# A change to a kernel

A Trainium2 kernel in Tile. Each change is traced through the code before it is run; then its result is given, and at the end why.

## The inputs

From the reference program:

~~~python
D_MODEL = 1024
BATCH = 1
SEQ = 512
DEPTH = 2
CHUNK = 64
Q_BLOCK = 128
N_MIXERS = 2
SB_HEADS = 16
SB_HEAD_DIM = D_MODEL // SB_HEADS
DIFF_HEADS = 8
DIFF_HEAD_DIM = D_MODEL // (2 * DIFF_HEADS)
DIFF_V_DIM = 2 * DIFF_HEAD_DIM
ROPE_THETA = 500000.0
ROT_DIM = DIFF_HEAD_DIM // 4
D_FF = -(-8 * D_MODEL // (3 * 256)) * 256
EPS = 1e-6
NEG_INF = -1e30
N_SB = (DEPTH + 1) // 2
N_DIFF = DEPTH // 2
kernel_name = 'hybrid_stickbreak_diffattn_swiglu'
_drawn_inputs = setup_inputs
def setup_inputs(seed: int = 0) -> dict:
    key = jax.random.key(seed)
    ks = jax.random.split(key, 16)
    f32 = jnp.float32
    d_attn = 3 * D_MODEL
    def normal(k, shape, scale):
        return jax.random.normal(k, shape, dtype=f32) * scale
    def gain(k, shape):
        return 1.0 + 0.02 * jax.random.normal(k, shape, dtype=f32)
    x = jax.random.normal(ks[0], (BATCH, SEQ, D_MODEL), dtype=f32)
    start = jax.random.randint(ks[1], (BATCH, 1), 0, 4096, dtype=jnp.int32)
    positions = start + jnp.arange(SEQ, dtype=jnp.int32)[None, :]
    return {
        'x': x,
        'positions': positions,
        'attn_norm': gain(ks[2], (DEPTH, D_MODEL)),
        'w_in': normal(ks[3], (DEPTH, D_MODEL, d_attn), D_MODEL ** -0.5),
        'w_out': normal(ks[4], (DEPTH, D_MODEL, D_MODEL), D_MODEL ** -0.5),
        'q_norm': gain(ks[5], (N_DIFF, DIFF_HEAD_DIM)),
        'k_norm': gain(ks[6], (N_DIFF, DIFF_HEAD_DIM)),
        'lambda_q1': normal(ks[7], (N_DIFF, DIFF_HEAD_DIM), 0.1),
        'lambda_k1': normal(ks[8], (N_DIFF, DIFF_HEAD_DIM), 0.1),
        'lambda_q2': normal(ks[9], (N_DIFF, DIFF_HEAD_DIM), 0.1),
        'lambda_k2': normal(ks[10], (N_DIFF, DIFF_HEAD_DIM), 0.1),
        'sub_norm': gain(ks[11], (N_DIFF, DIFF_V_DIM)),
        'ffn_norm': gain(ks[12], (DEPTH, D_MODEL)),
        'w_gate': normal(ks[13], (DEPTH, D_MODEL, D_FF), D_MODEL ** -0.5),
        'w_up': normal(ks[14], (DEPTH, D_MODEL, D_FF), D_MODEL ** -0.5),
        'w_down': normal(ks[15], (DEPTH, D_FF, D_MODEL), D_FF ** -0.5),
    }
def setup_inputs(seed=0):
    import zlib
    import numpy as np
    out = dict(_drawn_inputs(seed))
    spreads = {}
    factors = {'q_norm': 5.429,
     'k_norm': 5.455,
     'lambda_k1': 24.984,
     'lambda_q2': 28.878,
     'lambda_k2': 42.193,
     'sub_norm': 24.566,
     'ffn_norm': 2.99,
     'lambda_q1': 8.0}
    for name, (base, spread) in spreads.items():
        noise = np.random.default_rng([zlib.crc32(name.encode()), seed]).standard_normal(out[name].shape)
        drawn = base * np.exp(spread * noise) if base else spread * noise
        out[name] = __import__('jax').numpy.asarray(drawn.astype(out[name].dtype))
    for name, factor in factors.items():
        out[name] = (out[name] * factor).astype(out[name].dtype)
    return out
~~~

## The kernel

This version passes the check below.

~~~python
import math
from contextlib import ExitStack
import concourse.bass as bass
import concourse.tile as tile
from concourse import mybir
from concourse.masks import make_identity
from concourse._compat import with_exitstack
F32 = mybir.dt.float32
F32R = mybir.dt.float32r
BF16 = mybir.dt.bfloat16
I32 = mybir.dt.int32
AF = mybir.ActivationFunctionType
ALU = mybir.AluOpType
AX = mybir.AxisListType
PSUM = bass.MemoryType.PSUM
P = 128
S = 512
D = 1024
DFF = 2816
KT = D // P
TT = S // P
EPS = 1e-6
NEG = -1e30
LAM_INIT = 0.8 - 0.6 * math.exp(-0.3)
ROPE_THETA = 500000.0
ROT = 16
RSQRT_MAGIC = float(0x5F3759DF)
TCK = dict(schedule_with_timeline_sim=True)
HP = 28
THIRDS = ((0, 8), (8, 8), (16, 6))
TWO_PI_A = 6.28125
TWO_PI_B = 2029.0 / 2.0**20
TWO_PI_C = 2.0 * math.pi - TWO_PI_A - TWO_PI_B
@with_exitstack
def trunk(
    ctx: ExitStack,
    tc: tile.TileContext,
    xT: bass.AP,
    pos: bass.AP,
    g_attn: bass.AP,
    g_ffn: bass.AP,
    wqk0: bass.AP,
    wv0: bass.AP,
    wqk1: bass.AP,
    wv1: bass.AP,
    wo: bass.AP,
    wgu: bass.AP,
    wd0: bass.AP,
    wd1: bass.AP,
    wd2: bass.AP,
    q_norm: bass.AP,
    k_norm: bass.AP,
    lq1: bass.AP,
    lk1: bass.AP,
    lq2: bass.AP,
    lk2: bass.AP,
    sub_norm: bass.AP,
    outT: bass.AP,
):
    nc = tc.nc
    V, A, G, T = nc.vector, nc.scalar, nc.gpsimd, nc.tensor
    const = ctx.enter_context(tc.tile_pool(name="const", bufs=1))
    xp = ctx.enter_context(tc.tile_pool(name="xp", bufs=1))
    hp = ctx.enter_context(tc.tile_pool(name="hp", bufs=HP))
    wp = ctx.enter_context(tc.tile_pool(name="wp", bufs=3))
    tmp = ctx.enter_context(tc.tile_pool(name="tmp", bufs=4))
    sm = ctx.enter_context(tc.tile_pool(name="sm", bufs=4))
    mm = ctx.enter_context(tc.tile_pool(name="mm", bufs=2, space=PSUM))
    x = [xp.tile([P, S], F32, name=f"x{i}") for i in range(KT)]
    ga = const.tile([P, 2 * KT], F32, name="ga")
    gf = const.tile([P, 2 * KT], F32, name="gf")
    nc.scalar.dma_start(out=ga, in_=g_attn)
    nc.sync.dma_start(out=x[0], in_=xT[0])
    ident = const.tile([P, P], F32, name="ident")
    make_identity(nc, ident)
    identb = const.tile([P, P], BF16, name="identb")
    V.tensor_copy(identb, ident)
    ones = const.tile([P, P], F32, name="ones")
    V.memset(ones, 1.0)
    mask_sb = const.tile([P, P], BF16, name="mask_sb")
    V.memset(mask_sb, 0.0)
    G.affine_select(
        out=mask_sb,
        in_=mask_sb,
        pattern=[[-1, P]],
        compare_op=ALU.is_gt,
        fill=NEG,
        base=0,
        channel_multiplier=1,
    )
    mask_ch = const.tile([P, P], BF16, name="mask_ch")
    V.memset(mask_ch, 0.0)
    V.memset(mask_ch[0:64, 64:128], NEG)
    def wload(ap, cols=1024, eng=V):
        raw = wp.tile([P, 1024], F32, tag="raw", name="wraw")
        hi = wp.tile([P, 1024], F32R, tag="hi", name="whi")
        lo = wp.tile([P, 1024], F32R, tag="lo", name="wlo")
        nc.sync.dma_start(out=raw[:, :cols], in_=ap)
        A.activation(hi[:, :cols], raw[:, :cols], AF.Copy)
        eng.tensor_tensor(
            lo[:, :cols], raw[:, :cols], hi.bitcast(F32)[:, :cols], op=ALU.subtract
        )
        return hi, lo
    turn = [0]
    def wload_mix(ap):
        turn[0] += 1
        return wload(ap, eng=G if turn[0] % 3 == 0 else V)
    def rsqrt(v, n):
        u = sm.tile([P, 16], F32, tag="rs_u", name="rs_u")[:, :n]
        t = sm.tile([P, 16], F32, tag="rs_t", name="rs_t")[:, :n]
        V.tensor_scalar(
            u.bitcast(I32), v.bitcast(I32), -0.5, RSQRT_MAGIC, op0=ALU.mult, op1=ALU.add
        )
        for _ in range(3):
            V.scalar_tensor_tensor(t, u, -0.5, u, op0=ALU.mult, op1=ALU.mult)
            V.tensor_tensor(t, t, v, op=ALU.mult)
            V.scalar_tensor_tensor(u, t, 1.5, u, op0=ALU.add, op1=ALU.mult)
        return u
    class Norm:
        def __init__(self, g, off, want_bc):
            self.g, self.off = g, off
            self.want_bc, self.done = want_bc, False
            self.h = []
            self.s = tmp.tile([P, S], F32, tag="ssum", bufs=1, name="ssum")
        def scaled(self, i):
            gc = self.g[:, self.off + i : self.off + i + 1]
            hi = hp.tile([P, S], F32R, tag="t", name="hhi")
            lo = hp.tile([P, S], F32R, tag="t", name="hlo")
            A.activation(hi, x[i], AF.Copy, scale=gc)
            V.scalar_tensor_tensor(
                lo, x[i], gc, hi.bitcast(F32), op0=ALU.mult, op1=ALU.subtract
            )
            self.h.append((hi, lo))
        def square(self, i, eng=None):
            sq = self.s if i == 0 else tmp.tile([P, S], F32, tag="tmp", name="sq")
            if eng is None:
                A.activation(sq, x[i], AF.Square)
            else:
                eng.tensor_tensor(sq, x[i], x[i], op=ALU.mult)
            if i > 0:
                V.tensor_tensor(self.s, self.s, sq, op=ALU.add)
        def tile_done(self, i):
            self.scaled(i)
            self.square(i)
        def finish(self):
            if self.done:
                return
            self.done = True
            bc = self.want_bc
            ps = mm.tile([P, S], F32, tag="mm", name="ps_ss")
            for t in range(TT):
                T.matmul(
                    ps[:, t : t + 1],
                    self.s[:, t * P : (t + 1) * P],
                    ones[:, 0:1],
                    start=True,
                    stop=True,
                )
            v = sm.tile([P, 16], F32, tag="rs_v", name="rs_v")[:, :TT]
            V.tensor_scalar(v, ps[:, :TT], 1.0 / D, EPS, op0=ALU.mult, op1=ALU.add)
            u = rsqrt(v, TT)
            self.rstd = const.tile([P, TT], F32, tag=f"rstd_{self.off}_{self.g is gf}", name="rstd")
            V.tensor_copy(self.rstd, u)
            if bc:
                dg = tmp.tile([P, S], F32, tag="tmp", name="dg")
                V.tensor_tensor(
                    dg.rearrange("p (t q) -> p t q", t=TT),
                    ident.unsqueeze(1).to_broadcast([P, TT, P]),
                    self.rstd.unsqueeze(2).to_broadcast([P, TT, P]),
                    op=ALU.mult,
                )
                pb = mm.tile([P, S], F32, tag="mm", name="ps_bc")
                T.matmul(pb, ones, dg, start=True, stop=True)
                self.bc = tmp.tile([P, S], F32, tag="rbc", bufs=1, name="rbc")
                A.activation(self.bc, pb, AF.Copy)
    def mm3(ps, lh, rh, first, last):
        T.matmul(ps, lh[0], rh[0], start=first, stop=False)
        T.matmul(ps, lh[0], rh[1], start=False, stop=False)
        T.matmul(ps, lh[1], rh[0], start=False, stop=last)
    def gemm_t(ps, w, h, n=KT):
        for k in range(n):
            c = slice(k * P, (k + 1) * P)
            mm3(ps, (w[0][:, c], w[1][:, c]), h[k], k == 0, k == n - 1)
    def gemm_nat(unit_aps, h, evac, pre=None):
        ws = [wload_mix(ap) for ap in unit_aps]
        for t in range(TT):
            ts_ = slice(t * P, (t + 1) * P)
            ps = mm.tile([P, S], F32, tag="mm", name="ps_nat")[:, :256]
            for k in range(KT):
                w = ws[k // 4]
                c = slice((k % 4) * 256, (k % 4 + 1) * 256)
                mm3(
                    ps,
                    (h[k][0][:, ts_], h[k][1][:, ts_]),
                    (w[0][:, c], w[1][:, c]),
                    k == 0,
                    k == KT - 1,
                )
            if pre is not None and t == 0:
                pre()
            evac(t, ps)
    def out_proj(layer, half, og, hook=None, alt=None):
        for g in range(4):
            w = wload_mix(wo[layer, half, g])
            for mi in range(2):
                m = g * 2 + mi
                if alt is not None and m % 2 == 1:
                    ps = alt.tile([P, S], F32, tag="sc", name="ps_o")
                else:
                    ps = mm.tile([P, S], F32, tag="mm", name="ps_o")
                for kk in range(4):
                    c = slice(kk * 256 + mi * P, kk * 256 + (mi + 1) * P)
                    mm3(ps, (w[0][:, c], w[1][:, c]), og[kk], kk == 0, kk == 3)
                V.tensor_tensor(x[m], x[m], ps, op=ALU.add)
                if hook is not None:
                    hook(m)
    def stack_q(pool, src):
        q2 = pool.tile([P, 2, S], F32R, tag="q2", name="q2")
        for e in range(2):
            r = slice(e * 64, e * 64 + 64)
            o = slice(64 - e * 64, 128 - e * 64)
            A.activation(q2[r, e], src[r], AF.Copy)
            V.tensor_tensor(q2[o, e], src[r], q2.bitcast(F32)[r, e], op=ALU.subtract)
        return q2
    def stack_k(pool, src):
        k2 = pool.tile([P, 2, 2, S], F32R, tag="k2", name="k2")
        for e in range(2):
            r = slice(e * 64, e * 64 + 64)
            o = slice(64 - e * 64, 128 - e * 64)
            A.activation(k2[r, 0, e], src[r], AF.Copy)
            V.tensor_tensor(
                k2[r, 1, e], src[r], k2.bitcast(F32)[r, 0, e], op=ALU.subtract
            )
            G.dma_start(out=k2[o, :, e], in_=k2[r, :, e])
        return k2
    def scores(ps, q2, k2, e, qt, mask):
        n = max(2, qt + 1) * P
        qs = slice(qt * P, (qt + 1) * P)
        T.matmul(ps[:, :n], q2[:, e, qs], k2[:, 0, e, :n], start=True, stop=False)
        T.matmul(ps[:, qs], identb, mask, start=False, stop=False)
        T.matmul(ps[:, :n], q2[:, e, qs], k2[:, 1, e, :n], start=False, stop=True)
    def wt_group(tpp, wts, g, w0, w1):
        tiles = [(0, None)] if g == 0 else [(1, (0, 1)), (2, None)]
        for idx, kts in tiles:
            hi, lo = wts[idx]
            tp = tpp.tile([P, S], F32, tag="tp", name="tp")
            if kts is None:
                kt = 2 * g
                c0, c1 = slice(kt * P, (kt + 1) * P), slice((kt + 1) * P, (kt + 2) * P)
                T.transpose(tp[:, 128:256], w1[:, c1], ident)
                T.transpose(tp[:, 256:384], w0[:, c0], ident)
                T.transpose(tp[:, 384:512], w1[:, c0], ident)
                r = slice(128, 512)
            else:
                for kt in kts:
                    c = slice(kt * P, (kt + 1) * P)
                    T.transpose(tp[:, kt * 256 : kt * 256 + 128], w0[:, c], ident)
                    T.transpose(tp[:, kt * 256 + 128 : kt * 256 + 256], w1[:, c], ident)
                r = slice(0, 512)
            A.activation(hi[:, r], tp[:, r], AF.Copy)
            V.tensor_tensor(lo[:, r], tp[:, r], hi.bitcast(F32)[:, r], op=ALU.subtract)
    def wt_chunks(wts, g):
        out = []
        for kt in range(2 * g + 2):
            if kt // 2 == g:
                hi, lo = wts[0 if g == 0 else 2]
                c = slice(256, 512) if kt % 2 == 0 else slice(0, 256)
            else:
                hi, lo = wts[1]
                c = slice(kt * 256, kt * 256 + 256)
            out.append((kt, hi[:, c], lo[:, c]))
        return out
    def make_wts(pool):
        wts = []
        for i in range(3):
            hi = pool.tile([P, S], F32R, name=f"wt_hi{i}", bufs=1)
            lo = pool.tile([P, S], F32R, name=f"wt_lo{i}", bufs=1)
            if i != 1:
                V.memset(hi.bitcast(F32)[:, 0:128], 0.0)
                V.memset(lo.bitcast(F32)[:, 0:128], 0.0)
            wts.append((hi, lo))
        return wts
    def stick_layer(norm, nxt, first):
        h = norm.h
        with ExitStack() as st:
            vp = st.enter_context(tc.tile_pool(name="vp0", bufs=2))
            sp = st.enter_context(tc.tile_pool(name="sp0", bufs=2))
            at = st.enter_context(tc.tile_pool(name="at0", bufs=2))
            wtp = st.enter_context(tc.tile_pool(name="wt0", bufs=1))
            scp = st.enter_context(tc.tile_pool(name="sc0", bufs=3, space=PSUM))
            tpp = st.enter_context(tc.tile_pool(name="tp0", bufs=2, space=PSUM))
            avp = st.enter_context(tc.tile_pool(name="av0", bufs=1, space=PSUM))
            wts = make_wts(wtp)
            def v_chunk(c):
                v = vp.tile([P, TT, 4, P], F32R, tag="v", name="v0")
                def evac(t, ps):
                    rs = norm.rstd[:, t : t + 1]
                    src = ps.rearrange("p (h d) -> p h d", d=64)
                    A.activation(v[:, t, :, 0:64], src, AF.Copy, scale=rs)
                    V.scalar_tensor_tensor(
                        v[:, t, :, 64:128],
                        src,
                        rs,
                        v.bitcast(F32)[:, t, :, 0:64],
                        op0=ALU.mult,
                        op1=ALU.subtract,
                    )
                gemm_nat([wv0[c, j] for j in range(2)], h, evac, norm.finish)
                return v
            def q_stack(p):
                ps = mm.tile([P, S], F32, tag="mm", name="ps_q")
                gemm_t(ps, first.pop() if first else wload_mix(wqk0[p]), h)
                return stack_q(sp, ps)
            def k_stack(p):
                ps = mm.tile([P, S], F32, tag="mm", name="ps_k")
                gemm_t(ps, wload_mix(wqk0[8 + p]), h)
                t32 = tmp.tile([P, S], F32, tag="tmp", name="k32")
                V.tensor_tensor(t32, ps, norm.bc, op=ALU.mult)
                return stack_k(sp, t32)
            q2 = q_stack(0)
            norm.finish()
            k2 = k_stack(0)
            rp = sm.tile([P, TT], F32, tag="rp", bufs=1, name="rp")
            rn = sm.tile([P, TT], F32, tag="rn", bufs=1, name="rn")
            V.tensor_scalar_mul(rp, norm.rstd, 0.125)
            V.tensor_scalar_mul(rn, norm.rstd, -0.125)
            def weights(q2, k2, e, qt):
                n = (qt + 1) * P
                ps = scp.tile([P, S], F32, tag="sc", name="sc")
                scores(ps, q2, k2, e, qt, mask_sb)
                keep = at.tile([P, S], F32, tag="keep", name="keep")
                w = at.tile([P, S], F32, tag="w", bufs=4, name="w")
                c = slice(qt, qt + 1)
                A.activation(keep[:, :n], ps[:, :n], AF.Sigmoid, scale=rn[:, c])
                A.activation(w[:, :n], ps[:, :n], AF.Sigmoid, scale=rp[:, c])
                qq = at.tile([P, S], F32, tag="qq", name="qq")
                V.tensor_tensor_scan(
                    qq[:, :n][:, ::-1],
                    keep[:, :n][:, ::-1],
                    ones[:, 0:1].to_broadcast([P, n]),
                    1.0,
                    ALU.mult,
                    ALU.mult,
                )
                eng = G if qt % 2 == 1 else V
                eng.tensor_tensor(w[:, : n - 1], w[:, : n - 1], qq[:, 1:n], op=ALU.mult)
                return w
            def attend(hd, g, q2, k2, v, av):
                e = hd % 2
                w0 = weights(q2, k2, e, 2 * g)
                w1 = weights(q2, k2, e, 2 * g + 1)
                wt_group(tpp, wts, g, w0, w1)
                ch = wt_chunks(wts, g)
                o = av[:, g * 256 : g * 256 + 256]
                for i, (kt, hi, lo) in enumerate(ch):
                    l = v[:, kt, hd % 4]
                    T.matmul(o, l, hi, start=i == 0, stop=False)
                    T.matmul(o, l, lo, start=False, stop=i == len(ch) - 1)
            def av_done(e, av, o32):
                r = slice(e * 64, e * 64 + 64)
                t = tmp.tile([P, S], F32, tag="tmp", name="avt")
                A.activation(t[0:64], av[64:128], AF.Copy)
                V.tensor_tensor(o32[r], av[0:64], t[0:64], op=ALU.add)
            v = v_chunk(0)
            og = []
            for p in range(8):
                o32 = at.tile([P, S], F32, tag="o32", name="o32")
                av = avp.tile([P, S], F32, tag="av", name="av")
                attend(2 * p, 0, q2, k2, v, av)
                if p < 7:
                    q2n = q_stack(p + 1)
                attend(2 * p, 1, q2, k2, v, av)
                av_done(0, av, o32)
                if p < 7:
                    k2n = k_stack(p + 1)
                av = avp.tile([P, S], F32, tag="av", name="av")
                attend(2 * p + 1, 0, q2, k2, v, av)
                if p % 2 == 1 and p < 7:
                    vn = v_chunk(p // 2 + 1)
                else:
                    vn = v
                attend(2 * p + 1, 1, q2, k2, v, av)
                av_done(1, av, o32)
                hi = hp.tile([P, S], F32R, tag="t", name="ohi")
                lo = hp.tile([P, S], F32R, tag="t", name="olo")
                A.activation(hi, o32, AF.Copy)
                V.tensor_tensor(lo, o32, hi.bitcast(F32), op=ALU.subtract)
                og.append((hi, lo))
                q2, k2, v = q2n, k2n, vn
                if p == 6:
                    out_proj(0, 0, og[0:4])
            out_proj(0, 1, og[4:8], nxt.tile_done, scp)
    def ffn(layer, norm, hook):
        h = norm.h
        with ExitStack() as st:
            ap_ = st.enter_context(tc.tile_pool(name=f"ffa{layer}", bufs=24))
            ft = st.enter_context(tc.tile_pool(name=f"fft{layer}", bufs=3))
            fm = st.enter_context(tc.tile_pool(name=f"ffm{layer}", bufs=6, space=PSUM))
            for j, (f0, nf) in enumerate(THIRDS):
                a = []
                for f in range(f0, f0 + nf):
                    wg = wload(wgu[layer, 0, f])
                    pg = fm.tile([P, S], F32, tag="fm", name="ps_g")
                    gemm_t(pg, wg, h)
                    wu = wload(wgu[layer, 1, f])
                    pu = fm.tile([P, S], F32, tag="fm", name="ps_u")
                    gemm_t(pu, wu, h)
                    norm.finish()
                    g32 = ft.tile([P, S], F32, tag="g32", name="g32")
                    V.tensor_tensor(g32, pg, norm.bc, op=ALU.mult)
                    A.activation(g32, g32, AF.Silu)
                    u32 = ft.tile([P, S], F32, tag="u32", name="u32")
                    V.tensor_tensor(u32, pu, norm.bc, op=ALU.mult)
                    V.tensor_tensor(u32, u32, g32, op=ALU.mult)
                    hi = ap_.tile([P, S], F32R, tag="a", name="ahi")
                    lo = ap_.tile([P, S], F32R, tag="a", name="alo")
                    A.activation(hi, u32, AF.Copy)
                    V.tensor_tensor(lo, u32, hi.bitcast(F32), op=ALU.subtract)
                    a.append((hi, lo))
                wd = (wd0, wd1, wd2)[j]
                for m in range(KT):
                    w = wload(wd[layer, m], nf * P)
                    ps = fm.tile([P, S], F32, tag="fm", name="ps_d")
                    gemm_t(ps, w, a, nf)
                    V.tensor_tensor(x[m], x[m], ps, op=ALU.add)
                    if j == 2:
                        hook(m)
    cos = const.tile([P, TT, 8], F32, name="cos")
    sin = const.tile([P, TT, 8], F32, name="sin")
    gq = const.tile([P, 64], F32, name="gq")
    gk = const.tile([P, 64], F32, name="gk")
    gs = const.tile([P, 1], F32, name="gs")
    nlam = const.tile([P, 1], F32, name="nlam")
    phi = const.tile([P, 1], F32, name="phi")
    eps_phi = const.tile([P, 1], F32, name="eps_phi")
    thr = const.tile([P, 1], F32, name="thr")
    def setup_diff():
        with tc.tile_pool(name="setup", bufs=1) as sp:
            pi = sp.tile([P, TT], I32, name="pi")
            nc.sync.dma_start(out=pi, in_=pos)
            nc.sync.dma_start(out=gq, in_=q_norm.partition_broadcast(P))
            nc.sync.dma_start(out=gk, in_=k_norm.partition_broadcast(P))
            nc.sync.dma_start(out=gs, in_=sub_norm)
            V.tensor_scalar_mul(gq, gq, 0.125)
            V.tensor_tensor(gq[:, ROT:], gq[:, ROT:], gk[:, ROT:], op=ALU.mult)
            V.tensor_scalar_mul(gs, gs, 1.0 - LAM_INIT)
            es = []
            for i, (a, b) in enumerate(((lq1, lk1), (lq2, lk2))):
                ta = sp.tile([P, 64], F32, name=f"la{i}")
                tb = sp.tile([P, 64], F32, name=f"lb{i}")
                nc.sync.dma_start(out=ta, in_=a.partition_broadcast(P))
                nc.sync.dma_start(out=tb, in_=b.partition_broadcast(P))
                V.tensor_tensor(ta, ta, tb, op=ALU.mult)
                s = sp.tile([P, 1], F32, name=f"ls{i}")
                V.reduce_sum(s, ta, axis=AX.X)
                A.activation(s, s, AF.Exp)
                es.append(s)
            V.tensor_tensor(nlam, es[1], es[0], op=ALU.subtract)
            V.tensor_scalar_add(nlam, nlam, -LAM_INIT)
            V.tensor_scalar_mul(phi, nlam, -1.0)
            V.tensor_tensor(phi, phi, nlam, op=ALU.max)
            V.tensor_scalar_add(phi, phi, 1.0)
            V.reciprocal(phi, phi)
            V.tensor_scalar(eps_phi, phi, phi, EPS, op0=ALU.mult, op1=ALU.mult)
            V.tensor_scalar(thr, phi, 2.0**64, 1.8e19, op0=ALU.mult, op1=ALU.min)
            V.tensor_tensor(thr, thr, thr, op=ALU.mult)
            pf = sp.tile([P, TT], F32, name="pf")
            V.tensor_copy(pf, pi)
            r = sp.tile([P, TT, 8], F32, name="r")
            for j in range(8):
                f = float(
                    __import__("numpy").float32(ROPE_THETA ** (-(2.0 * j) / ROT))
                )
                V.tensor_scalar_mul(r[:, :, j], pf, f)
            k = sp.tile([P, TT, 8], F32, name="k")
            kh = sp.tile([P, TT, 8], F32, name="kh")
            def rnd(out, src, mul, magic):
                V.tensor_scalar(out, src, mul, magic, op0=ALU.mult, op1=ALU.add)
                V.tensor_scalar_add(out, out, -magic)
            def sub(kk, c):
                V.scalar_tensor_tensor(r, kk, -c, r, op0=ALU.mult, op1=ALU.add)
            m1 = 1.5 * 2.0**23
            for _ in range(2):
                rnd(k, r, 1.0 / (2.0 * math.pi), m1)
                rnd(kh, k, 1.0, m1 * 2.0**11)
                V.tensor_tensor(k, k, kh, op=ALU.subtract)
                sub(kh, TWO_PI_A)
                sub(kh, TWO_PI_B)
                sub(k, TWO_PI_A)
                sub(k, TWO_PI_B)
                sub(kh, TWO_PI_C)
                sub(k, TWO_PI_C)
            pi32 = 3.1415925
            V.tensor_scalar(r, r, -pi32, pi32, op0=ALU.max, op1=ALU.min)
            A.activation(sin, r, AF.Sin)
            A.activation(r, r, AF.Abs)
            V.tensor_scalar(r, r, -1.0, 0.5 * math.pi, op0=ALU.mult, op1=ALU.add)
            A.activation(cos, r, AF.Sin)
    def diff_layer(norm, nxt):
        h = norm.h
        with ExitStack() as st:
            vp = st.enter_context(tc.tile_pool(name="vp1", bufs=2))
            sp = st.enter_context(tc.tile_pool(name="sp1", bufs=2))
            qp = st.enter_context(tc.tile_pool(name="qp1", bufs=3))
            at = st.enter_context(tc.tile_pool(name="at1", bufs=2))
            wtp = st.enter_context(tc.tile_pool(name="wt1", bufs=1))
            scp = st.enter_context(tc.tile_pool(name="sc1", bufs=3, space=PSUM))
            tpp = st.enter_context(tc.tile_pool(name="tp1", bufs=2, space=PSUM))
            avp = st.enter_context(tc.tile_pool(name="av1", bufs=1, space=PSUM))
            wts = make_wts(wtp)
            def v_chunk(c):
                vh = vp.tile([P, TT, 256], F32R, tag="vh", name="v1h")
                vl = vp.tile([P, TT, 256], F32R, tag="vl", name="v1l")
                def evac(t, ps):
                    rs = norm.rstd[:, t : t + 1]
                    A.activation(vh[:, t], ps, AF.Copy, scale=rs)
                    V.scalar_tensor_tensor(
                        vl[:, t],
                        ps,
                        rs,
                        vh.bitcast(F32)[:, t],
                        op0=ALU.mult,
                        op1=ALU.subtract,
                    )
                gemm_nat([wv1[c, j] for j in range(2)], h, evac, norm.finish)
                return vh, vl
            def qk_chunk(c, which):
                t_ = qp.tile([P, TT, 256], F32, tag="qk", name="qk_nat")
                ss = sm.tile([P, 16], F32, tag="rs_v", name="qk_ss")
                def evac(t, ps):
                    A.activation(t_[:, t], ps, AF.Copy, scale=norm.rstd[:, t : t + 1])
                    if t % 2 == 1:
                        sq = tmp.tile([P, S], F32, tag="tmp", name="qk_sq")
                        A.activation(
                            sq.rearrange("p (t d) -> p t d", t=2),
                            t_[:, t - 1 : t + 1],
                            AF.Square,
                        )
                        V.reduce_sum(
                            ss[:, (t - 1) * 4 : (t + 1) * 4],
                            sq.rearrange("p (g d) -> p g d", d=64),
                            axis=AX.X,
                        )
                gemm_nat([wqk1[which * 4 + c, j] for j in range(2)], h, evac, norm.finish)
                V.tensor_scalar(ss, ss, 1.0 / 64, EPS, op0=ALU.mult, op1=ALU.add)
                u = rsqrt(ss, 16)
                f3 = t_.rearrange("p t (g d) -> p (t g) d", d=64)
                V.tensor_tensor(
                    f3, f3, u.unsqueeze(2).to_broadcast([P, 16, 64]), op=ALU.mult
                )
                g_ = gq if which == 0 else gk[:, :ROT]
                fg = f3 if which == 0 else f3[:, :, :ROT]
                G.tensor_tensor(
                    fg, fg, g_.unsqueeze(1).to_broadcast(list(fg.shape)), op=ALU.mult
                )
                f4 = t_.rearrange("p t (g d) -> p t g d", d=64)
                x1, x2 = f4[:, :, :, 0:8], f4[:, :, :, 8:16]
                cb = cos.unsqueeze(2).to_broadcast([P, TT, 4, 8])
                sb = sin.unsqueeze(2).to_broadcast([P, TT, 4, 8])
                m = [
                    sm.tile([P, TT, 4, 8], F32, tag=f"rope{i}", bufs=1, name=f"rope{i}")
                    for i in range(4)
                ]
                G.tensor_tensor(m[0], x1, cb, op=ALU.mult)
                G.tensor_tensor(m[1], x2, sb, op=ALU.mult)
                G.tensor_tensor(m[2], x2, cb, op=ALU.mult)
                G.tensor_tensor(m[3], x1, sb, op=ALU.mult)
                G.tensor_tensor(x1, m[0], m[1], op=ALU.subtract)
                G.tensor_tensor(x2, m[2], m[3], op=ALU.add)
                return t_
            def head_stacks(qn, kn, hh):
                out = []
                for src, stack in ((qn, stack_q), (kn, stack_k)):
                    tp = tpp.tile([P, S], F32, tag="tp", name="tqk")
                    for t in range(TT):
                        T.transpose(
                            tp[:, t * P : (t + 1) * P],
                            src[:, t, hh * P : (hh + 1) * P],
                            ident,
                        )
                    out.append(stack(sp, tp))
                return out
            def weights(q2, k2, qt):
                n = (qt + 1) * P
                nm = sm.tile([P, 2], F32, tag="nm", name="nm")
                ss = sm.tile([P, 2], F32, tag="s12", name="s12")
                e1 = at.tile([P, S], F32, tag="e1", bufs=4, name="e1")
                e2 = at.tile([P, S], F32, tag="e2", name="e2")
                for e, o in ((0, e1), (1, e2)):
                    ps = scp.tile([P, S], F32, tag="sc", name="sc")
                    scores(ps, q2, k2, e, qt, mask_ch)
                    V.reduce_max(nm[:, e : e + 1], ps[:, :n], axis=AX.X, negate=True)
                    A.activation(
                        o[:, :n],
                        ps[:, :n],
                        AF.Exp,
                        bias=nm[:, e : e + 1],
                        accum_out=ss[:, e : e + 1],
                    )
                c = sm.tile([P, 2], F32, tag="c", name="c")
                V.reciprocal(c, ss)
                G.tensor_tensor(
                    e1[:, :n], e1[:, :n], c[:, 0:1].to_broadcast([P, n]), op=ALU.mult
                )
                V.tensor_tensor(c[:, 1:2], c[:, 1:2], nlam, op=ALU.mult)
                V.scalar_tensor_tensor(
                    e1[:, :n], e2[:, :n], c[:, 1:2], e1[:, :n], op0=ALU.mult, op1=ALU.add
                )
                return e1
            def attend(hh, g, q2, k2, v, av):
                w0 = weights(q2, k2, 2 * g)
                w1 = weights(q2, k2, 2 * g + 1)
                wt_group(tpp, wts, g, w0, w1)
                ch = wt_chunks(wts, g)
                o = av[:, g * 256 : g * 256 + 256]
                hs = slice(hh * P, (hh + 1) * P)
                for i, (kt, hi, lo) in enumerate(ch):
                    mm3(
                        o,
                        (v[0][:, kt, hs], v[1][:, kt, hs]),
                        (hi, lo),
                        i == 0,
                        i == len(ch) - 1,
                    )
            def head_out(av):
                ot = tmp.tile([P, S], F32, tag="tmp", name="ot")
                A.activation(ot, av, AF.Copy, scale=phi)
                tp = tpp.tile([P, S], F32, tag="tp", name="tn")
                for t in range(TT):
                    c = slice(t * P, (t + 1) * P)
                    T.transpose(tp[:, c], ot[:, c], ident)
                sq = tmp.tile([P, S], F32, tag="tmp", name="osq")
                A.activation(sq, tp, AF.Square)
                v = sm.tile([P, 16], F32, tag="rs_v", name="o_ss")[:, :TT]
                V.reduce_sum(v, sq.rearrange("p (t d) -> p t d", d=P), axis=AX.X)
                fin = sm.tile([P, TT], F32, tag="fin", name="fin")
                V.tensor_scalar(fin, v, thr, None, op0=ALU.is_lt)
                V.tensor_scalar(v, v, 1.0 / P, eps_phi, op0=ALU.mult, op1=ALU.add)
                u = rsqrt(v, TT)
                V.tensor_tensor(u, u, fin, op=ALU.mult)
                on = tmp.tile([P, S], F32, tag="tmp", name="on")
                V.tensor_tensor(
                    on.rearrange("p (t d) -> p t d", d=P),
                    tp.rearrange("p (t d) -> p t d", d=P),
                    u.unsqueeze(2).to_broadcast([P, TT, P]),
                    op=ALU.mult,
                )
                tb = tpp.tile([P, S], F32, tag="tp", name="tb")
                for t in range(TT):
                    c = slice(t * P, (t + 1) * P)
                    T.transpose(tb[:, c], on[:, c], ident)
                hi = hp.tile([P, S], F32R, tag="t", name="ohi")
                lo = hp.tile([P, S], F32R, tag="t", name="olo")
                A.activation(hi, tb, AF.Copy, scale=gs)
                V.scalar_tensor_tensor(
                    lo, tb, gs, hi.bitcast(F32), op0=ALU.mult, op1=ALU.subtract
                )
                return hi, lo
            qn, kn = qk_chunk(0, 0), qk_chunk(0, 1)
            st_next = head_stacks(qn, kn, 0)
            v = vn = v_chunk(0)
            og = []
            for hd in range(8):
                hh = hd % 2
                q2, k2 = st_next
                if hh == 0:
                    st_next = head_stacks(qn, kn, 1)
                av = avp.tile([P, S], F32, tag="av", name="av")
                attend(hh, 0, q2, k2, v, av)
                if hh == 0 and hd < 6:
                    qn = qk_chunk(hd // 2 + 1, 0)
                    kn = qk_chunk(hd // 2 + 1, 1)
                if hh == 1 and hd < 7:
                    st_next = head_stacks(qn, kn, 0)
                attend(hh, 1, q2, k2, v, av)
                if hh == 1 and hd < 7:
                    vn = v_chunk(hd // 2 + 1)
                if hd == 7:
                    out_proj(1, 0, og[0:4])
                og.append(head_out(av))
                v = vn
            out_proj(1, 1, og[4:8], nxt.tile_done, scp)
    def store(m):
        nc.sync.dma_start(out=outT[m], in_=x[m])
    n0 = Norm(ga, 0, True)
    first = [wload(wqk0[0])]
    for i in range(1, KT):
        nc.sync.dma_start(out=x[i], in_=xT[i])
    nc.sync.dma_start(out=gf, in_=g_ffn)
    for i in range(KT):
        n0.scaled(i)
    for i in range(KT):
        n0.square(i, G)
    n1 = Norm(gf, 0, True)
    stick_layer(n0, n1, first)
    setup_diff()
    n2 = Norm(ga, KT, False)
    ffn(0, n1, n2.tile_done)
    n3 = Norm(gf, KT, True)
    diff_layer(n2, n3)
    ffn(1, n3, store)
_OUT = ("outT", (KT, P, S))
def _layout(i):
    import numpy as np
    c = np.ascontiguousarray
    w_in, w_out, w_down = i["w_in"], i["w_out"], i["w_down"]
    gu = np.stack([i["w_gate"], i["w_up"]], axis=1)
    d = w_down.reshape(2, 22, P, KT, P).transpose(0, 3, 2, 1, 4)
    return {
        "xT": c(i["x"].reshape(S, D).T).reshape(KT, P, S),
        "pos": c(i["positions"].reshape(TT, P).T),
        "g_attn": c(i["attn_norm"].reshape(2 * KT, P).T),
        "g_ffn": c(i["ffn_norm"].reshape(2 * KT, P).T),
        "wqk0": c(
            w_in[0, :, : 2 * D].reshape(KT, P, 16, P).transpose(2, 1, 0, 3)
        ).reshape(16, P, 1024),
        "wv0": c(
            w_in[0, :, 2 * D :].reshape(2, 4, P, 4, 256).transpose(3, 0, 2, 1, 4)
        ).reshape(4, 2, P, 1024),
        "wqk1": c(
            w_in[1, :, : 2 * D].reshape(2, 4, P, 8, 256).transpose(3, 0, 2, 1, 4)
        ).reshape(8, 2, P, 1024),
        "wv1": c(
            w_in[1, :, 2 * D :].reshape(2, 4, P, 4, 256).transpose(3, 0, 2, 1, 4)
        ).reshape(4, 2, P, 1024),
        "wo": c(
            w_out.reshape(2, 2, 4, P, 4, 256).transpose(0, 1, 4, 3, 2, 5)
        ).reshape(2, 2, 4, P, 1024),
        "wgu": c(gu.reshape(2, 2, KT, P, 22, P).transpose(0, 1, 4, 3, 2, 5)).reshape(
            2, 2, 22, P, 1024
        ),
        "wd0": c(d[:, :, :, 0:8]).reshape(2, KT, P, 1024),
        "wd1": c(d[:, :, :, 8:16]).reshape(2, KT, P, 1024),
        "wd2": c(d[:, :, :, 16:22]).reshape(2, KT, P, 768),
        "q_norm": i["q_norm"].reshape(64),
        "k_norm": i["k_norm"].reshape(64),
        "lq1": i["lambda_q1"].reshape(64),
        "lk1": i["lambda_k1"].reshape(64),
        "lq2": i["lambda_q2"].reshape(64),
        "lk2": i["lambda_k2"].reshape(64),
        "sub_norm": i["sub_norm"].reshape(P, 1),
    }
def kernel(**inputs):
    import numpy as np
    import concourse.bacc as bacc
    from concourse.bass_utils import run_bass_kernel_spmd
    laid = _layout({k: np.asarray(v) for k, v in inputs.items()})
    nc = bacc.Bacc("TRN2", target_bir_lowering=False, num_devices=1)
    arrays, args = {}, []
    for name, a in laid.items():
        a = np.ascontiguousarray(a)
        arrays[f"in_{name}"] = a
        args.append(
            nc.dram_tensor(
                f"in_{name}", a.shape, mybir.dt.from_np(a.dtype), kind="ExternalInput"
            ).ap()
        )
    name, shape = _OUT
    args.append(nc.dram_tensor(name, shape, F32, kind="ExternalOutput").ap())
    with tile.TileContext(nc) as tc:
        trunk(tc, *args)
    r = run_bass_kernel_spmd(nc, [arrays], core_ids=[0])
    o = np.asarray(r.results[0][name])
    return np.ascontiguousarray(o.reshape(D, S).T).reshape(1, S, D)
~~~

## The check

Each version is built for the chip and then run in the instruction-level simulator with its race detector on. The run must end, and the outputs must be finite and agree with the reference within bounds. A version can fail by a data race, a semaphore race, a deadlock, NaN or inf, wrong values, a read of memory that it has not written, or a refusal by the build. The simulator fills memory that was never written with NaN and refuses most reads of bytes that still belong to an earlier tile. Tile gives a tile its slot at its first write; tiles of one tag take their slots in the order in which the code first writes them, while other ready work may be reordered; a deadlock over slots is found when the kernel is built.

## Change 1, to the kernel above

~~~diff
--- before.py
+++ after.py
@@ -400,10 +400,11 @@
                 a = []
                 for f in range(f0, f0 + nf):
                     wg = wload(wgu[layer, 0, f])
-                    pg = fm.tile([P, S], F32, tag="fm", name="ps_g")
+                    fp, ftag = (mm, "mm") if f == 0 else (fm, "fm")
+                    pg = fp.tile([P, S], F32, tag=ftag, name="ps_g")
                     gemm_t(pg, wg, h)
                     wu = wload(wgu[layer, 1, f])
-                    pu = fm.tile([P, S], F32, tag="fm", name="ps_u")
+                    pu = fp.tile([P, S], F32, tag=ftag, name="ps_u")
                     gemm_t(pu, wu, h)
                     norm.finish()
                     g32 = ft.tile([P, S], F32, tag="g32", name="g32")
@@ -501,7 +502,7 @@
         with ExitStack() as st:
             vp = st.enter_context(tc.tile_pool(name="vp1", bufs=2))
             sp = st.enter_context(tc.tile_pool(name="sp1", bufs=2))
-            qp = st.enter_context(tc.tile_pool(name="qp1", bufs=3))
+            qp = st.enter_context(tc.tile_pool(name="qp1", bufs=4))
             at = st.enter_context(tc.tile_pool(name="at1", bufs=2))
             wtp = st.enter_context(tc.tile_pool(name="wt1", bufs=1))
             scp = st.enter_context(tc.tile_pool(name="sc1", bufs=3, space=PSUM))
@@ -669,12 +670,12 @@
                 attend(hh, 0, q2, k2, v, av)
                 if hh == 0 and hd < 6:
                     qn = qk_chunk(hd // 2 + 1, 0)
-                    kn = qk_chunk(hd // 2 + 1, 1)
                 if hh == 1 and hd < 7:
                     st_next = head_stacks(qn, kn, 0)
+                    vn = v_chunk(hd // 2 + 1)
                 attend(hh, 1, q2, k2, v, av)
-                if hh == 1 and hd < 7:
-                    vn = v_chunk(hd // 2 + 1)
+                if hh == 0 and hd < 6:
+                    kn = qk_chunk(hd // 2 + 1, 1)
                 if hd == 7:
                     out_proj(1, 0, og[0:4])
                 og.append(head_out(av))
~~~

### Trace

1. The diff, hunk by hunk.
   - `ffn`: for `f == 0`, `pg` and `pu` come from pool `mm`, tag `mm` (2 PSUM banks), instead of `fm`, tag `fm` (6 banks). Other values of `f` keep `fm`.
   - `diff_layer` pools: `qp` goes from `bufs=3` to `bufs=4`, tag `qk`, `[P, TT, 256]` F32.
   - Head loop: `v_chunk` moves before `attend(hh, 1, ...)` on odd heads. The key `qk_chunk` moves after it on even heads.

2. Shapes and legality of the first hunk. `[P, S]` F32 is 512 × 4 = 2048 B, one bank in either pool. TensorE writes it and VectorE reads it with `norm.bc` from SBUF, so there is one PSUM input. The banks are 2 + 6 = 8, as before. Nothing here is illegal.

3. Who else uses tag `mm` during `f == 0`? `norm.finish()` comes straight after `gemm_t(pu, wu, h)`. Its body runs only if `self.done` is false. In `stick_layer`, `norm.finish` belongs to `n0`, while `n1` gets only `nxt.tile_done`, which calls `scaled` and `square`. So on entering `ffn(0, n1, ...)`, `n1.done` is False and the body runs: `ps = mm.tile(... name="ps_ss")`, then `pb = mm.tile(... name="ps_bc")`.

4. Slots of tag `mm` by hand at layer 0, `j = 0`, `f = 0`.
   - The earlier `mm` tiles are `ps_o` tiles of `out_proj`, each freed after its add into `x[m]`. Both slots can therefore come free.
   - `pg` takes one slot at its first matmul (`k = 0`).
   - `pu` takes the other at its first matmul.
   - `ps_ss` is the third tile and needs `pg` or `pu` released.

5. Can either be released before `ps_ss` is written? The only reader of `pg` is `V.tensor_tensor(g32, pg, norm.bc, op=ALU.mult)`, and that of `pu` is `V.tensor_tensor(u32, pu, norm.bc, ...)`. Both read `norm.bc`. That is written by `A.activation(self.bc, pb, AF.Copy)`, which needs `pb`, which needs `dg`, `self.rstd`, `rsqrt(v, TT)`, and finally `ps[:, :TT]` of `ps_ss`. The chain is `ps_ss` slot → release of `pg` → `norm.bc` → `ps_bc` → `ps_ss`. It is a closed cycle.

6. Could reordering let `ps_ss` in first? Tiles of one tag are first written in code order, and `pg` and `pu` precede `ps_ss` in the code. No slot is left on any schedule. In the earlier code `pg` and `pu` sat in `fm`, leaving both `mm` slots for `ps_ss` and `ps_bc`, so this wait did not exist.

7. Does the larger `qp` run out of space first? Per partition in `diff_layer`, in bytes:
   - `const`: 2976, small tiles padded to 32.
   - `xp` 16384, `hp` 28 × 2048 = 57344, `wp` 9 × 4096 = 36864, `tmp` 12288.
   - `sm`: 768 + 64 + 2048 + 512 = 3392. The shared sum is 129248.
   - `vp` 16384, `sp` 8192 + 16384 = 24576, `qp` 4 × 4096 = 16384, `at` 12288, `wt` 12288. This sum is 81920.
   The total is 211168, against about 208 KiB = 212992 by the Trainium skill's SBUF page. That leaves about 1,700 B, so it fits by this count.

8. Head loop, first trips. At `hd = 0`, `head_stacks(qn, kn, 1)` is issued before `qn` is renamed. `kn` is replaced after the second `attend`, which uses only `q2, k2, v`. At `hd = 1`, `head_stacks(qn, kn, 0)` sees both new tiles. With four `qk` slots the old and new pairs coexist.

9. Middle and end. At `hd = 3`, `vn` takes the second `vp` slot while `v` serves `attend(hh, 1, ...)`; the tile from two chunks back was last read at `hd = 1`. At `hd = 6` no q or k chunk is made, and at `hd = 7` no `vn`. `v = vn` still falls at the end of each trip, so values are preserved.

10. Weighing. The moved chunks preserve their data and the space sum closes with a narrow margin. The `mm` cycle occurs at the first FFN block, depends on no timing, and is a cycle over slots, which the build should detect before any simulation. `ffn(1, n3, store)` repeats the pattern, since `n3` is likewise unfinished. The forecast is a deadlock.

Verdict before the run: it deadlocks (chance of passing: 2 in 100).

### Result

The version deadlocked.

~~~text
DeadlockException: Deadlock detected!
Tile ps_ss_3118 (needed by I-3119, InstMatmult from kernel.py::152) is waiting for a slot of tag 'mm' of pool 'mm' (bufs=2); all of that tag's slots are held by ps_g_3062, ps_u_3093.
Tile ps_g_3377 (needed by I-3378, InstMatmult from kernel.py::177) is waiting for a slot of tag 'fm' of pool 'ffm0' (bufs=6); all of that tag's slots are held by ps_g_3161, ps_g_3233, ps_g_3305, ps_u_3192, ps_u_3264, ps_u_3336.
Tile whi_3475 (needed by I-3478, InstActivation from kernel.py::99) is waiting for a slot of tag 'hi' of pool 'wp' (bufs=3); all of that tag's slots are held by whi_3372, whi_3403, whi_3444.
Tile wraw_3587 (needed by I-3590, InstDMACopy from kernel.py::98) is waiting for a slot of tag 'raw' of pool 'wp' (bufs=3); all of that tag's slots are held by wraw_3474, wraw_3515, wraw_3546.
If the tiles on a line above must be live at the same time, raise bufs= for their tag or give some of them another tag.
  line 761, in kernel: with tile.TileContext(nc) as tc:
~~~

## Trying a fix

Steps 4 to 6 found it: the message's ps_ss_3118 waits on the two mm slots of ps_g_3062 and ps_u_3093; its other lines queue behind. The norm must finish before both tiles are written. Moving norm.finish() above them supplies that and keeps pg and pu in mm.

~~~diff
--- before.py
+++ after.py
@@ -401,4 +401,5 @@
                 for f in range(f0, f0 + nf):
                     wg = wload(wgu[layer, 0, f])
+                    norm.finish()
                     fp, ftag = (mm, "mm") if f == 0 else (fm, "fm")
                     pg = fp.tile([P, S], F32, tag=ftag, name="ps_g")
@@ -407,5 +408,4 @@
                     pu = fp.tile([P, S], F32, tag=ftag, name="ps_u")
                     gemm_t(pu, wu, h)
-                    norm.finish()
                     g32 = ft.tile([P, S], F32, tag="g32", name="g32")
                     V.tensor_tensor(g32, pg, norm.bc, op=ALU.mult)
~~~

ps_ss and ps_bc now precede pg and pu in tag mm, and their readers need neither product, so both slots come free in both layers. The sum of squares is complete, since the hooks for all eight x tiles come before ffn in the code. The margin in SBUF stays narrow: diff_layer with four qk slots leaves only about 1,700 B by step 7. The moved chunks keep their tiles and values, so a pass is likely. Chance of passing: 91 in 100.

The patched version passed the check.

The run confirms that the closed cycle is gone in both `ffn` calls and that four `qk` slots with the moved chunks pass together; no run tested those alone, and the patched version was not run on a chip. The patch cures the fault, keeping `pg` and `pu` in `mm`. Their first matmuls in the `f == 0` pass now come after the first writes of `ps_ss` and `ps_bc`. "The norm must finish before both tiles are written" is too strong: one free `mm` slot would serve `ps_ss`, then `ps_bc`.

## Why change 1 failed

Two rules on slots decide it: tiles of one tag are first written in code order, as the section on the check states, and a slot comes back only after its tile's last use. Before the change, `pg` and `pu` drew on `fm`, so both `mm` slots stayed open to the tiles inside `norm.finish()`, and its late call did no harm.

On a chip. The build stops while the instructions are being ordered, so no program exists and nothing reaches a chip.

The trace in hindsight. The forecast of a deadlock was right. Step 5 decided it, and step 6 closed the escape by reordering.

The patched version keeps `bufs=4` and the moved chunks, which settles the space question of step 7 and bears out steps 8 and 9 for this check. The repeat in `ffn(1, n3, store)` that step 10 names is covered by the same moved line, since both layers run it.

To carry over. When an accumulator is moved into another PSUM pool, list every tile of the same tag there that must be written before the accumulator's reader can run, including those made inside helpers such as `norm.finish()`. Follow them in code order, and compare the number live together, accumulators included, with `bufs`.
